# A change to a kernel

A Trainium2 kernel in raw Bass. Each change is traced through the code before it is run; then its result is given, and at the end why.

## The inputs

From the reference program:

~~~python
D_MODEL = 1024
BATCH = 1
SEQ = 2048
DEPTH = 1
N_MIXERS = 2
NORM_EPS = 1e-6
GLA_HEADS = 4
GLA_DK = D_MODEL // 2
GLA_DV = D_MODEL
GLA_DK_HEAD = GLA_DK // GLA_HEADS
GLA_DV_HEAD = GLA_DV // GLA_HEADS
GLA_RANK = 16
GLA_TAU = 16.0
GLA_CHUNK = 64
GLA_IN = 2 * GLA_DK + GLA_DV + GLA_RANK + GLA_DV
DSW_HEADS = 16
DSW_HEAD_DIM = D_MODEL // DSW_HEADS
DSW_WIDTH = DSW_HEADS * DSW_HEAD_DIM
DSW_GROUPS = ((128, 1), (512, 4), (2048, 16))
N_GROUPS = len(DSW_GROUPS)
DSW_IN = N_GROUPS * 3 * DSW_WIDTH + DSW_WIDTH
REL_BUCKETS = 32
REL_MAX_DIST = 2048
CTX_LEN = 256
GRID_W = 64
D_MIX = D_MODEL
D_ATTN = D_MIX // 2
D_CONV = D_MIX - D_ATTN
HEAD_DIM = 64
N_Q_HEADS = D_ATTN // HEAD_DIM
N_KV_HEADS = 2
GROUP = N_Q_HEADS // N_KV_HEADS
ROPE_AXIS_DIM = HEAD_DIM // 2
ROPE_THETA = 10000.0
Q_BLOCK = 128
CONV_WIDTH = 31
CONV_PAD = (CONV_WIDTH - 1) // 2
EPS = 1e-6
Q_LO, Q_HI = 0, D_ATTN
K_LO, K_HI = Q_HI, Q_HI + N_KV_HEADS * HEAD_DIM
D_IN = ZC_HI
def setup_inputs(seed=0):
    out = dict(first_inputs(seed))
    for name, value in second_inputs(seed + 1).items():
        if name != "x":
            out[name + "_2"] = value
    return out
def setup_inputs(seed=0):
    import zlib
    import numpy as np
    out = dict(_drawn_inputs(seed))
    spreads = {}
    factors = {'ctx_2': 8.0,
     'b_mod_2': 4.063,
     'norm_w_2': 3.521,
     'q_norm_w_2': 8.0,
     'k_norm_w_2': 8.0,
     'conv_b_2': 8.0,
     'conv_ln_w_2': 4.416,
     'conv_ln_b_2': 8.0,
     'b_pw_2': 8.0}
    for name, (base, spread) in spreads.items():
        noise = np.random.default_rng([zlib.crc32(name.encode()), seed]).standard_normal(out[name].shape)
        drawn = base * np.exp(spread * noise) if base else spread * noise
        out[name] = __import__('jax').numpy.asarray(drawn.astype(out[name].dtype))
    for name, factor in factors.items():
        out[name] = (out[name] * factor).astype(out[name].dtype)
    return out
~~~

## The kernel

This version passes the check below. Parts that the changes do not touch are left out, as marked.

~~~python
from contextlib import ExitStack
import numpy as np
import concourse.bass as bass
from concourse import mybir
F32 = mybir.dt.float32
F32R = mybir.dt.float32r
U32 = mybir.dt.uint32
ALU = mybir.AluOpType
ACT = mybir.ActivationFunctionType
AX_X = mybir.AxisListType.X
ds = bass.ds
P = 128
SEQ, D = 2048, 1024
KT = D // P
TB = 512
NB = SEQ // TB
NT = TB // P
EPS = 1e-6
UP = 1
GLA_H, GLA_DK, GLA_DV, RANK, CHUNK = 4, 128, 256, 16, 64
# ... lines 21 to 39 left out
def pools(nc, ctx, phase):
    def sb(name, shape, dt=F32):
        return ctx.enter_context(nc.sbuf_tensor(f"{phase}_{name}", shape, dt))
    def ps(name, shape, dt=F32):
        return ctx.enter_context(nc.psum_tensor(f"{phase}_{name}", shape, dt))
    made = []
    starters = (nc.sync, nc.scalar, nc.vector, nc.gpsimd, nc.tensor)
    def sem(name):
        made.append(nc.alloc_semaphore(f"{phase}_{name}"))
        starters[len(made) % len(starters)].sem_inc(made[-1], UP)
        return made[-1]
    ctx.callback(lambda: clear(nc, made))
    return sb, ps, sem
def modulation(nc, d, keep):
    with ExitStack() as ctx:
        sb, ps, sem = pools(nc, ctx, "mod")
# ... lines 56 to 159 left out
def gla_block(nc, d, keep):
    NPROJ = 24
    NW = NPROJ + KT
# ... lines 163 to 169 left out
    with ExitStack() as ctx:
        sb, ps, sem = pools(nc, ctx, "gla")
# ... lines 172 to 202 left out
        ones = sb("ones", [P, P])
# ... lines 204 to 206 left out
        T = [ps(f"bank_t{i}", [P, TB]) for i in range(2)]
# ... lines 208 to 216 left out
        consts, glr_split, cleared = sem("consts"), sem("glr_split"), sem("cleared")
# ... lines 218 to 245 left out
        with nc.Block() as block:
            @block.sync
            def _(sp):
# ... lines 249 to 253 left out
                def load_raw(n):
                    g, col0 = n // 4, P * (n % 4)
                    src, at = (w_in, g * TB) if g < 4 else (w_in, g * TB + RANK) if g < 6 else (w_out, (g - 6) * TB)
# ... lines 257 to 507 left out
            def _(act):
# ... lines 509 to 528 left out
                def shift_x(b, chunks):
                    act.wait_ge(qs_dve, UP + b * 8)
                    act.wait_ge(qs_pool, UP + b * 8)
                    for c in chunks:
                        act.wait_ge(xt, UP + b * 8 + c + 1)
                        act.activation(turned_x(c), XB[c % 2][:], ACT.Identity, bias=modv[:, 0, c:c + 1],
                                       scale=gains[:, 0, c:c + 1]).then_inc(hf, 1)
# ... lines 536 to 563 left out
                for b in range(0, NB):
                    act.wait_ge(glr_done, UP + b + 1)
                    act.activation(glr_t[:], T[0][0:RANK, :], ACT.Copy).then_inc(glr_copied, 1)
                    for j in range(8):
# ... lines 568 to 570 left out
                        act.activation(qk[:, j // 4, j % 4, :], G[j % 2][:], ACT.Copy,
                                       scale=float(GLA_DK) ** -0.5 if j < 4 else 1.0).then_inc(proj_out, 1)
# ... lines 573 to 657 left out
            def _(dve):
# ... lines 659 to 703 left out
                for b in range(0, NB):
                    if b:
                        norm_x1(b - 1)
                    for j in range(8):
# ... lines 708 to 710 left out
                        dve.tensor_copy(v_tok[:, :, tok(j)], T[j % 2][:].rearrange("p (t i) -> p t i", t=NT)).then_inc(v_copied, 1)
                        if j == 2:
                            dve.wait_ge(zstep, UP + b * 3 + 3)
                            dve.scalar_tensor_tensor(eb[:], zb[:], 0.0, eb[:], ALU.min, ALU.subtract).then_inc(la, 1)
                            dve.wait_ge(la, UP + b + 1)
                        if j == 3:
                            for h in range(GLA_H):
                                dve.tensor_tensor_scan(zb[:, h, :], reset[:], eb[:, h, :], 0.0, ALU.mult, ALU.add).then_inc(scan, 1)
# ... lines 719 to 721 left out
                    def mask_scores(t):
# ... lines 723 to 725 left out
                        dve.copy_predicated(att[:], sel[:].rearrange("p (h i) -> p h i", h=1).broadcast_to([P, GLA_H, P]),
# ... lines 727 to 731 left out
                    for t in range(PER):
                        u = b * PER + t
                        dve.wait_ge(exps, UP + u * 5 + 5)
                        for h in range(GLA_H):
                            dve.wait_ge(kv, UP + u * 4 + 2 + h // 2 * 2)
                            dve.scalar_tensor_tensor(s_mid[:, h, :], s_in[:, t % 2, h, :], dec[:, h, 0:1], kv_at(h, 0),
                                                     ALU.mult, ALU.add).then_inc(smid, 1)
                        for h in range(GLA_H):
                            dve.wait_ge(smid, UP + u * 4 + h + 1)
                            dve.scalar_tensor_tensor(s_in[:, 1 - t % 2, h, :], s_mid[:, h, :], dec[:, h, 1:2], kv_at(h, 1),
                                                     ALU.mult, ALU.add).then_inc(snew, 1)
# ... lines 743 to 745 left out
                        dve.tensor_scalar(ost[:, 1, :], ost[:, 0, :], 1.0 / GLA_DV, EPS, ALU.mult, ALU.add).then_inc(oms, 1)
# ... lines 747 to 750 left out
                        for i in range(2):
# ... lines 752 to 760 left out
                            dve.scalar_tensor_tensor(xr[:, r, :], tmp[:, 4 + r % 2, :], 1.0, G[r % 2][:], ALU.add, ALU.mult).then_inc(r_done, 1)
                    def rest_of_y(c):
                        dve.wait_ge(y_hi, UP + b * 8 + c + 1)
                        dve.tensor_tensor(a_lo[:, c, :], xr[:, c, :], a_hi[:, c, :].bitcast(F32), ALU.subtract).then_inc(y_lo, 1)
# ... lines 765 to 769 left out
                    def add_squares(c):
# ... lines 771 to 775 left out
                        dve.tensor_tensor(eb[:, 3, :], tmp[:, 0, :] if c == 1 else eb[:, 3, :], tmp[:, c % 2, :], ALU.add).then_inc(sq_added, 1)
                    def add_x(c):
                        dve.wait_ge(proj, UP + b * NW + NPROJ + c + 1)
                        dve.wait_ge(xr_copied, UP + b * 8 + c + 1)
                        dve.scalar_tensor_tensor(o_t[:, c, :], G[c % 2][:], modv[:, 0, 16 + c:17 + c], tmp[:, 2 + c % 2, :],
                                                 ALU.mult, ALU.add).then_inc(x1, 1)
# ... lines 782 to 795 left out
KEYS, CTX = SEQ + 256, 256
TAPS, PAD = 31, 15
LAG = 16
CONV_AT = TB + LAG
def projections(nc, d, keep):
    NW = 22
# ... lines 802 to 807 left out
    with ExitStack() as ctx:
        sb, ps, sem = pools(nc, ctx, "proj")
# ... lines 810 to 814 left out
        w_lo = [sb(f"w_lo{s}", [P, KT, P], F32R) for s in range(RING)]
        UB = 2 * LAG
        conv_in = sb("conv_in", [P, NCH, UB + SEQ + PAD])
# ... lines 818 to 824 stand in the diff
        conv_rows = qraw[0:TAPS, 4, :]
# ... lines 826 to 834 stand in the diff
        h_landed, hsq, hadded, nsum, nms, nln, nrs0, nstep, hm, u_done_hi, u_done = (
# ... lines 836 to 843 stand in the diff
        vraw = qraw[:, 5, :]
        vout = vraw.rearrange("p (t i) -> p t i", t=NT)
        hms, hrs, ht = sb("hms", [P, TB]), sb("hrs", [P, TB]), sb("ht", [P, TB])
# ... lines 847 to 852 stand in the diff
        x_ctx = conv_acc[:].rearrange("p c n -> p (c n)")[:, 0:NC * D].rearrange("p (t n) -> p t n", t=NC)
        u_ctx = qsin
        u_ctx_hi, u_ctx_lo = u_hi[1][:, :, 0:CTX], u_lo[1][:, :, 0:CTX]
        k_ctx, k_sq = qraw[:, 0, 0:CTX], qraw[:, 0, CTX:2 * CTX]
        k_ms, k_rs = qraw[:, 1, 0:CTX], qraw[:, 1, CTX:2 * CTX]
        k_t, v_ctx = qraw[:, 2, 0:CTX], qraw[:, 2, CTX:2 * CTX]
# ... lines 859 to 865 stand in the diff
        ck_done, cv_done, ck_read, cv_read, ck_sum, ck_ms, ck_ln, ck_rs0, ck_step, ck_out, cv_turned, cv_out, ctx_stored = (
            sem(n) for n in ("ck_done", "cv_done", "ck_read", "cv_read", "ck_sum", "ck_ms", "ck_ln", "ck_rs0", "ck_step", "ck_out",
                             "cv_turned", "cv_out", "ctx_stored"))
# ... lines 869 to 871 left out
        def add_h(eng, b, k):
# ... lines 873 to 875 left out
            eng.tensor_tensor(hrs[:], hsquare[0][:] if k == 1 else hrs[:], hsquare[k % 2][:], ALU.add).then_inc(hadded, 1)
# ... lines 877 to 879 left out
        with nc.Block() as block:
            @block.sync
            def _(sp):
# ... lines 883 to 898 stand in the diff
                        if j == 4 and b:
                            sp.wait_ge(taps, UP + b * NTAP)
                            sp.dma_start(conv_y[:, 2:4, ds(b * TB, TB)], conv_acc[:, 2:4, 0:TB]).then_inc(conv_stored[1], 16)
                        if j == 17:
                            sp.wait_ge(taps, UP + b * NTAP + NTAP // 2)
                            sp.dma_start(conv_y[:, 0:2, ds((b + 1) * TB, window(b))], conv_acc[:, 0:2, 0:window(b)]).then_inc(conv_stored[0], 16)
                        if j == 20 and b + 2 < NB:
                            sp.wait_ge(u_done, UP + b * 8 + 16)
                            sp.dma_start(hbuf[:], h1t[:, :, ds((b + 2) * TB, TB)]).then_inc(h_landed, 16)
# ... lines 908 to 924 stand in the diff
                    sp.wait_ge(conv_stored[p], UP + 16 * NB)
                sp.wait_ge(q_stored, UP + 16 * 5 * NB)
                sp.wait_ge(v_stored, UP + 16 * NB)
# ... lines 928 to 930 left out
                sp.wait_ge(ctx_stored, UP + 32)
            @block.gpsimd
            def _(pool):
# ... lines 934 to 939 stand in the diff
                            if j == 4:
# ... lines 941 to 958 stand in the diff
                def sum_h(b):
                    pe.wait_ge(nms, UP + b)
                    pe.wait_ge(hadded, UP + (b + 1) * (KT - 1))
                    pe.matmul(BN[:], ones[:], hrs[:], start=True, stop=True).then_inc(nsum, 1)
                def turn_ctx():
                    pe.wait_ge(x_n, UP + NC)
                    for c in range(KT):
                        if c >= 2:
                            pe.wait_ge(x_u, UP + c - 1)
                        bank = (BV, BQ)[c % 2]
# ... lines 969 to 971 left out
                def project_ctx():
                    for slot, bank, done in ((2, BK, ck_done), (3, BX, cv_done)):
                        pe.wait_ge(pair_landed[slot], UP + 32)
                        for k in range(KT):
                            pe.wait_ge(x_lo, UP + k + 1)
                            for n, (w, u) in enumerate(((w_hi[slot], u_ctx_hi), (w_hi[slot], u_ctx_lo), (w_lo[slot], u_ctx_hi))):
                                last = pe.matmul(bank[:, 0:CTX], w[:, k, :], u[:, k, :], start=(k == 0 and n == 0),
                                                 stop=(k == KT - 1 and n == 2))
                        last.then_inc(done, 1)
                def finish_ctx():
                    pe.wait_ge(ones_landed, UP + 16)
                    pe.wait_ge(ck_read, UP + 1)
                    pe.matmul(BQ[:, 0:CTX], head_ones[:], k_sq, start=True, stop=True).then_inc(ck_sum, 1)
                    pe.wait_ge(cv_read, UP + 1)
                    for t in range(NC):
                        last = pe.transpose(BV[:, P * t:P * (t + 1)], v_ctx[:, P * t:P * (t + 1)], ident[:])
# ... lines 988 to 991 left out
                def turn(b, j):
# ... lines 993 to 1004 left out
                        if 9 <= j < 14:
                            i = j - 9
                            pe.wait_ge(q_sq, UP + b * 5 + i + 1)
                            if i == 0:
                                pe.wait_ge(q_step, UP + b * 4)
# ... lines 1010 to 1023 stand in the diff
                            pe.wait_ge(cv_out, UP + 1)
                            for t in range(NT):
                                last = pe.transpose(BV[:, P * t:P * (t + 1)], vraw[:, P * t:P * (t + 1)], ident[:])
# ... lines 1027 to 1036 left out
            def _(act):
# ... lines 1038 to 1041 left out
                def rsqrt_h(b):
# ... lines 1043 to 1045 left out
                    act.activation(hrs[:], hrs[:], ACT.Exp, scale=-0.5).then_inc(nrs0, 1)
# ... lines 1047 to 1053 left out
                def shift_ctx(c):
# ... lines 1055 to 1057 left out
                    act.activation(u_ctx[:, c % 2, 0:CTX], (BV, BQ)[c % 2][:, 0:CTX], ACT.Identity, bias=modv[:, 2, c:c + 1],
                                   scale=gains[:, 2, c:c + 1]).then_inc(x_u, 1)
# ... lines 1060 to 1071 left out
                act.activation(x_st[:, 2, :], x_st[:, 2, :], ACT.Exp, scale=-0.5).then_inc(x_rs0, 1)
# ... lines 1073 to 1080 left out
                act.wait_ge(conv_w_turned, UP + 1)
                act.activation(conv_w[:].rearrange("p c k -> p (c k)"), BS[:, 0:4 * TAPS], ACT.Copy, scale=0.5).then_inc(conv_w_done, 1)
                act.wait_ge(conv_w_done, UP + 1)
                act.activation(spare[:], conv_w[:, 0, 0:1], ACT.Copy).then_inc(evac, 1)
# ... lines 1085 to 1090 stand in the diff
                act.wait_ge(cv_done, UP + 1)
                act.activation(v_ctx, BX[:, 0:CTX], ACT.Copy).then_inc(cv_read, 1)
                for n in range(2, RING):
                    load_pair(n)
                for b in range(NB):
                    for j in range(NW):
                        if b == 0 and j == 3:
                            act.wait_ge(cv_turned, UP + 1)
                            act.activation(v_ctx_out, BV[:, 0:CTX].rearrange("p (t i) -> p t i", t=NC), ACT.Copy).then_inc(cv_out, 1)
# ... lines 1100 to 1102 left out
                            act.activation(k_rs, k_rs, ACT.Exp, scale=-0.5).then_inc(ck_rs0, 1)
                        if b == 0 and j == 8:
                            act.wait_ge(ctx_stored, UP + 32)
                        if j == 14:
                            act.wait_ge(q_sum, UP + b * 5 + 5)
# ... lines 1108 to 1113 stand in the diff
                            if j == 4:
                                act.wait_ge(h_landed, UP + b * 16 + 32)
                                act.wait_ge(nstep, UP + b * 4 + 4)
# ... lines 1117 to 1121 left out
                        if j < 8:
# ... lines 1123 to 1126 left out
                            if j % 2 == 0:
                                act.activation(ga[:, j // 2 % 2, :], G[0][:], ACT.Copy).then_inc(evac, 1)
                            else:
                                act.activation(gt[:, j // 2 % 2, :], G[1][:], ACT.Tanh, scale=0.5).then_inc(evac, 1)
                        elif j < 13:
                            i = j - 8
                            if i == 0:
                                act.wait_ge(q_sum, UP + b * 5)
                                act.wait_ge(q_stored, UP + b * 80)
                            else:
                                act.wait_ge(q_sum, UP + b * 5 + i)
                            act.activation(qsq[:], G[j % 2][:], ACT.Square).then_inc(q_sq, 1)
                            act.activation(qraw[:, i, :], G[j % 2][:], ACT.Copy).then_inc(evac, 1)
                        elif j == 13:
                            act.wait_ge(v_stored, UP + b * 16)
                            act.activation(vraw, G[j % 2][:], ACT.Copy).then_inc(evac, 1)
                        else:
# ... lines 1144 to 1148 left out
                            act.activation(ga[:, i % 2, :], G[j % 2][:], ACT.Copy).then_inc(zraw, 1)
                            act.activation(gt[:, i % 2, :], G[j % 2][:], ACT.Tanh, scale=0.5).then_inc(evac, 1)
                        if j == 9 and b + 1 < NB:
                            rsqrt_h(b + 1)
                        if j == 16:
                            act.wait_ge(vt, UP + b + 1)
                            act.activation(vout, BV[:].rearrange("p (t i) -> p t i", t=NT), ACT.Copy).then_inc(v_out, 1)
            @block.vector
            def _(dve):
                def mean_h(b):
                    dve.wait_ge(nsum, UP + b + 1)
                    dve.tensor_scalar(hms[:], BN[:], 1.0 / D, EPS, ALU.mult, ALU.add).then_inc(nms, 1)
# ... lines 1161 to 1166 left out
                def rest_u(b, k):
                    dve.wait_ge(u_done_hi, UP + b * 8 + k + 1)
                    dve.scalar_tensor_tensor(u_lo[b % 2][:, k, :], hbuf[:, k, :], modv[:, 1, k:k + 1], u_hi[b % 2][:, k, :].bitcast(F32),
                                             ALU.add, ALU.subtract).then_inc(u_done, 1)
                def tap(b, m):
                    c, k = m // (2 * TAPS) * 2 + m % 2, m % (2 * TAPS) // 2
                    src = conv_in[:, c, ds(b * TB + (UB - LAG - PAD + k), window(b))]
                    acc = conv_acc[:, c, 0:window(b)]
                    if k == 0:
                        dve.tensor_scalar(acc, src, conv_w[:, c, 0:1], None, ALU.mult).then_inc(taps, 1)
# ... lines 1177 to 1182 stand in the diff
                    dve.tensor_copy(u_ctx_hi[:, c, :], u_ctx[:, c % 2, 0:CTX]).then_inc(x_hi, 1)
                    dve.wait_ge(x_hi, UP + c + 1)
                    dve.tensor_tensor(u_ctx_lo[:, c, :], u_ctx[:, c % 2, 0:CTX], u_ctx_hi[:, c, :].bitcast(F32), ALU.subtract).then_inc(x_lo, 1)
                dve.wait_ge(x_sq, UP + NC)
                dve.tensor_scalar(x_st[:, 1, :], x_st[:, 0, :], 1.0 / D, EPS, ALU.mult, ALU.add).then_inc(x_ms, 1)
# ... lines 1188 to 1205 left out
                for b in range(NB):
                    for j in range(NW):
                        if j < 8 and j % 2:
                            dve.wait_ge(evac, UP + b * NW + j + 2)
                            dst = conv_in[:, j // 2, ds(b * TB + UB, TB)]
                            dve.scalar_tensor_tensor(dst, gt[:, j // 2 % 2, :], 1.0, ga[:, j // 2 % 2, :], ALU.add, ALU.mult).then_inc(glu, 1)
                        if b == 0 and j == 2:
                            dve.wait_ge(ck_sum, UP + 1)
                            dve.tensor_scalar(k_ms, BQ[:, 0:CTX], 1.0 / HD, EPS, ALU.mult, ALU.add).then_inc(ck_ms, 1)
# ... lines 1215 to 1220 left out
                        if j == 14:
                            dve.wait_ge(q_rs0, UP + b + 1)
                            dve.scalar_tensor_tensor(qt[:], BS[0:NHD, :], EPS, qrs[:], ALU.add, ALU.mult).then_inc(q_step, 1)
                            dve.wait_ge(q_step, UP + b * 4 + 1)
# ... lines 1225 to 1245 stand in the diff
                            rs_h(b + 1)
                        if 11 <= j < 11 + KT and b + 1 < NB:
                            scale_h(b + 1, j - 11)
                        if 12 <= j < 12 + KT and b + 1 < NB:
                            rest_u(b + 1, j - 12)
                        if j >= 14:
# ... lines 1252 to 1255 left out
                            dve.scalar_tensor_tensor(zout[:, i % 2, :], gt[:, i % 2, :], 1.0, ga[:, i % 2, :], ALU.add, ALU.mult).then_inc(z_done, 1)
# ... lines 1257 to 1260 left out
                        for m in range(done, done + TAPS_OF_TURN[j]):
                            if m == CARRIED + NTAP // 2:
                                dve.wait_ge(glu, UP + b * 4 + 4)
                                dve.wait_ge(conv_stored[1], UP + 16 * b)
                            if m >= CARRIED:
# ... lines 1266 to 1271 stand in the diff
    NKT = KEYS // P
    NPR = NKT // 2
    POOL_ADDS = 6
# ... lines 1275 to 1279 left out
    PIECES = [(qt, n) for qt in range(NT) for n in range(-(-KEYS // TB))]
    NP = len(PIECES)
    PIECES_OF_TURN = [0, 0, 4, 0, 4, 0, 0, 0, 0, 4, 4, 0, 0, 0, 4, 0, 0, 0]
    TURN_PIECES = [list(range(sum(PIECES_OF_TURN[:kt]), sum(PIECES_OF_TURN[:kt + 1]))) for kt in range(NKT)]
    assert sum(PIECES_OF_TURN) == NP
    with ExitStack() as ctx:
        sb, ps, sem = pools(nc, ctx, "att")
# ... lines 1287 to 1291 left out
        ones = sb("ones", [P, P])
# ... lines 1293 to 1303 left out
        S = [ps(f"bank_s{i}", [P, TB]) for i in range(SBANKS)]
        M = [ps(f"bank_m{i}", [P, TB]) for i in range(MBANKS)]
        O = ps("bank_o", [P, TB])
# ... lines 1307 to 1336 left out
        with nc.Block() as block:
            @block.sync
            def _(sp):
                sp.dma_start(ones[:], d["ones"]).then_inc(ones_landed, 16)
                def load_q(i, s):
                    row, col = (i // NB) * HD, (i % NB) * TB
                    for half in range(2):
                        sp.dma_start(q_raw[s][HD * half:HD * (half + 1), :], d["qt"][ds(row, HD), ds(col, TB)]).then_inc(q_landed[s], 16)
                def copy_q(i, s):
                    sp.wait_ge(q_hi_done, UP + i + 1)
                    need(sp, s_done, (i - 1) * NKT)
                    for dst in (q_a[s], q_b[s]):
                        sp.dma_start(dst[0:HD, :].bitcast(F32), q_c[s][0:HD, :].bitcast(F32)).then_inc(q_copied[s], 16)
                load_q(0, 0)
                for g in range(NKV):
                    for half in range(2):
                        sp.dma_start(k_raw[g][HD * half:HD * (half + 1), :], d["kt"][HD * g:HD * (g + 1), :]).then_inc(k_landed[g], 16)
# ... lines 1354 to 1360 left out
                def body(i, s, g, before, after):
# ... lines 1362 to 1366 left out
                    if before is not None:
                        sp.wait_ge(o_done, UP + i)
                        sp.dma_start(d["att"][ds(((i - 1) // NB) * HD, HD), ds(((i - 1) % NB) * TB, TB)], o_out[:]).then_inc(o_stored, 16)
# ... lines 1370 to 1390 left out
            def _(pe):
                def piece(i, s, g, p):
                    qt, n = PIECES[p]
# ... lines 1394 to 1511 left out
            def _(dve):
# ... lines 1513 to 1516 left out
                def reduce(i, p):
                    qt, n = PIECES[p]
# ... lines 1519 to 1582 left out
def output(nc, d, keep):
    NC = 4
    TILES = NC + KT
    with ExitStack() as ctx:
        sb, ps, sem = pools(nc, ctx, "out")
# ... lines 1588 to 1604 left out
        ones = sb("ones", [P, P])
# ... lines 1606 to 1608 left out
        T = [ps(f"bank_t{i}", [P, TB]) for i in range(2)]
        BM, BV = ps("bank_m", [P, TB]), ps("bank_v", [P, TB])
# ... lines 1611 to 1627 left out
        with nc.Block() as block:
            @block.sync
            def _(sp):
# ... lines 1631 to 1633 left out
                for n in range(NWT):
# ... lines 1635 to 1638 left out
                    if n < 2:
                        src = d["w_pw_2"].rearrange("(k p) n -> p k n", p=P)[:, 2 * n:2 * n + 2, :]
                        dst = w_raw[n % 4].rearrange("p (k n) -> p k n", k=2)
                    else:
                        src, dst = d["w_out_2"][P * (n - 2):P * (n - 1), :], w_raw[n % 4]
# ... lines 1644 to 1723 left out
            def _(act):
# ... lines 1725 to 1755 left out
                def round_w(n):
                    act.wait_ge(w_landed[n % 4], UP + 16 * (n // 4) + 16)
                    if n < 2:
                        act.activation(wp_hi[:, 2 * n:2 * n + 2, :], w_raw[n % 4].rearrange("p (k n) -> p k n", k=2), ACT.Copy,
                                       scale=0.5).then_inc(w_hi_done, 1)
# ... lines 1761 to 1793 left out
            def _(dve):
                def bias_y(b):
                    dve.wait_ge(y_landed, UP + 16 * b + 16)
                    for k in range(NC):
                        dve.tensor_scalar(y[:, k, :], y[:, k, :], col("conv_b_2", k), None, ALU.add).then_inc(biased, 1)
                    for k in range(1, NC):
# ... lines 1800 to 1804 left out
                        dve.tensor_tensor(acc[:], y[:, 0, :] if k == 1 else acc[:], y[:, k, :], ALU.add).then_inc(y_added, 1)
                def centre_y(b):
                    dve.wait_ge(mean_sum, UP + b + 1)
                    for k in range(NC):
                        dve.scalar_tensor_tensor(y[:, k, :], BM[:], -1.0 / TB, y[:, k, :], ALU.mult, ALU.add).then_inc(centred, 1)
                def add_squares(b):
                    for k in range(1, NC):
# ... lines 1812 to 1814 left out
                        dve.tensor_tensor(acc[:], sq[:] if k == 1 else acc[:], (sq, th)[k % 2][:], ALU.add).then_inc(sq_added, 1)
                def var_y(b):
                    dve.wait_ge(var_sum, UP + b + 1)
                    dve.tensor_scalar(sq[:], BV[:], 1.0 / TB, EPS, ALU.mult, ALU.add).then_inc(var_done, 1)
# ... lines 1819 to 1824 left out
                def swish_y(b):
                    for k in range(NC):
                        dve.wait_ge(tanh_done, UP + 4 * b + k + 1)
                        dve.tensor_scalar(y[:, k, :], y[:, k, :], col("conv_ln_b_2", k), None, ALU.add).then_inc(shifted, 1)
                        dve.wait_ge(shifted, UP + 4 * b + k + 1)
                        dve.scalar_tensor_tensor(y[:, k, :], th[:], 1.0, y[:, k, :], ALU.add, ALU.mult).then_inc(swished, 1)
                def rest_y(b):
                    for k in range(NC):
                        dve.wait_ge(c_hi_done, UP + 4 * b + k + 1)
                        dve.tensor_tensor(c_lo[:, k, :], y[:, k, :], c_hi[:, k, :].bitcast(F32), ALU.subtract).then_inc(c_lo_done, 1)
                def rest_f(b, k):
                    dve.wait_ge(f_hi_done, UP + 8 * b + k + 1)
                    dve.tensor_tensor(f_lo[:, k, :], z[:, k, :], f_hi[:, k, :].bitcast(F32), ALU.subtract).then_inc(f_lo_done, 1)
# ... lines 1838 to 1840 left out
                for n in range(2):
                    dve.wait_ge(w_hi_done, UP + n + 1)
                    dve.scalar_tensor_tensor(wp_lo[:, 2 * n:2 * n + 2, :], w_raw[n % 4].rearrange("p (k n) -> p k n", k=2), 0.5,
                                             wp_hi[:, 2 * n:2 * n + 2, :].bitcast(F32), ALU.mult, ALU.subtract).then_inc(wp_lo_done, 1)
# ... lines 1845 to 1850 left out
                with dve.Fori(0, NB) as b:
# ... lines 1852 to 1858 left out
                    for j in range(NC):
                        dve.wait_ge(prod, UP + TILES * b + j + 1)
                        dve.scalar_tensor_tensor(z[:, NC + j, :], G[j % 2][:], col("b_pw_2", j), z[:, NC + j, :], ALU.add, ALU.mult).then_inc(gated, 1)
# ... lines 1862 to 1864 left out
                    for c in range(KT):
                        dve.wait_ge(prod, UP + TILES * b + NC + c + 1)
                        dve.scalar_tensor_tensor(h1[:, c, :], G[c % 2][:], half_gate[:, c:c + 1], h1[:, c, :], ALU.mult, ALU.add).then_inc(x_out, 1)
# ... lines 1868 to 1879 left out
SCRATCH = {"h1t": (D, SEQ), "qt": (512, SEQ), "kt": (P, KEYS), "vtok": (KEYS, P), "za": (512, SEQ), "zc": (512, SEQ),
# ... lines 1881 to 1884 left out
def program(nc, d, phases=PHASES):
    with ExitStack() as ctx:
        keep = {"ident": ctx.enter_context(nc.sbuf_tensor("ident_sb", [P, P], F32)),
                "cols": ctx.enter_context(nc.sbuf_tensor("cols", [P, P], F32)),
                "modv": ctx.enter_context(nc.sbuf_tensor("modv", [P, 3, 24], F32)),
                "gains": ctx.enter_context(nc.sbuf_tensor("gains", [P, 3, 8], F32)),
                "half_gn": ctx.enter_context(nc.sbuf_tensor("half_gn", [P, 2], F32))}
        for phase in phases:
            phase(nc, d, keep)
def shape_constants():
# ... lines 1895 to 1906 stand in the diff
    angle = place * freqs[i % 16][:, None].astype(np.float32)
# ... lines 1908 to 1917 stand in the diff
_LEADING_ONE = [n for n in _INS if n not in ("final_g", "c_ctx_2")]
def kernel(**inputs):
    import concourse.bacc as bacc
# ... lines 1921 to 1923 left out
    for name in _INS:
        a = np.ascontiguousarray(inputs[name])
# ... lines 1926 to 1936 left out
    return np.asarray(result.results[0]["out_0"]).reshape(1, SEQ, D)
~~~

## The check

Each version is built for the chip and then run in the instruction-level simulator with its race detector on. The run must end, and the outputs must be finite and agree with the reference within bounds. A version can fail by a data race, a semaphore race, a deadlock, NaN or inf, wrong values, a read of memory that it has not written, or a refusal by the build. The simulator fills memory that was never written with NaN and refuses most reads of bytes that still belong to an earlier tile. The race detector takes semaphore waits and drains, with what follows from them, as order. Queue order serves between TensorE's matmuls and transposes, except in the row-tile case below; on another engine it does not order a compute instruction's write after an earlier compute instruction's read, whatever the distance. It also counts as data races, when nothing orders them, two engines on one PSUM bank and 32-partition quadrant, reads included; two matmuls from different row tiles of one tiling mode into one bank and quadrant; and two Pool instructions in which different Q7 cores both read or both write the same 16 partitions, the cores being counted from each operand's start partition. A wait on an engine's compute instruction covers its earlier compute instructions. Most reads of SBUF or PSUM bytes last written under another tensor's name are refused, padding included.

## Change 1, to the kernel above

~~~diff
--- before.py
+++ after.py
@@ -818,7 +818,7 @@
         CW = TB + LAG
         conv_acc = sb("conv_acc", [P, NCH, CW])
         conv_w = sb("conv_w", [P, 4, TAPS])
-        rot_t, ones = sb("rot_t", [P, P]), sb("ones", [P, P])
+        ones = sb("ones", [P, P])
         cos, sin = sb("cos", [P, TB]), sb("sin", [P, TB])
         ga, gt = sb("ga", [P, 2, TB]), sb("gt", [P, 2, TB])
         qraw = sb("qraw", [P, 6, TB])
@@ -826,9 +826,13 @@
         qsq = sb("qsq", [P, TB])
         NHD = 10
         qrs, qt, eps = sb("qrs", [NHD, TB]), sb("qt", [NHD, TB]), sb("eps", [NHD, 1])
-        head_sum, head_spread = sb("head_sum", [P, 5, NHD]), sb("head_spread", [NHD, 5, P])
+        head_sum = sb("head_sum", [P, 5, NHD])
+        NSP = 32 + NHD
+        head_spread = sb("head_spread", [NSP, 5, P], F32R)
+        qrs_parts = sb("qrs_parts", [NSP, TB], F32R)
+        spread_raw = qraw[0:NSP, 2:4, :].rearrange("p a b -> p (a b)")[:, 0:5 * P]
         G = [ps(f"bank_g{i}", [P, TB]) for i in range(2)]
-        BN, BS, BR, BV, BQ = (ps(n, [P, TB]) for n in ("bank_n", "bank_s", "bank_r", "bank_v", "bank_q"))
+        BN, BS, BV, BQ = (ps(n, [P, TB]) for n in ("bank_n", "bank_s", "bank_v", "bank_q"))
         consts, cleared, conv_w_turned, conv_w_done = (sem(n) for n in ("consts", "cleared", "conv_w_turned", "conv_w_done"))
         pair_landed = [sem(f"pair_landed{s}") for s in range(RING)]
         proj, evac = sem("proj"), sem("evac")
@@ -836,8 +840,8 @@
             sem(n) for n in ("h_landed", "hsq", "hadded", "nsum", "nms", "nln", "nrs0", "nstep", "hm", "u_done_hi", "u_done"))
         glu, taps = sem("glu"), sem("taps")
         conv_stored = [sem(f"conv_stored{p}") for p in range(NCH // 2)]
-        q_sq, q_sum, q_ln, q_rs0, q_step, q_spread, q_n, q_rot, q_sin, q_cos, q_done, q_stored, cs_landed = (
-            sem(n) for n in ("q_sq", "q_sum", "q_ln", "q_rs0", "q_step", "q_spread", "q_n", "q_rot", "q_sin", "q_cos", "q_done", "q_stored", "cs_landed"))
+        q_sq, q_sum, q_ln, q_rs0, q_step, q_hi, q_lo, q_spread, q_n, q_sin, q_cos, q_done, q_stored, cs_landed = (
+            sem(n) for n in ("q_sq", "q_sum", "q_ln", "q_rs0", "q_step", "q_hi", "q_lo", "q_spread", "q_n", "q_sin", "q_cos", "q_done", "q_stored", "cs_landed"))
         vt, v_out, v_stored, z_done = (sem(n) for n in ("vt", "v_out", "v_stored", "z_done"))
         z_stored = [sem(f"z_stored{i}") for i in range(2)]
         zout = sb("zout", [P, 2, TB])
@@ -847,6 +851,8 @@
         hsquare = (ht, hms)
         spare = sb("spare", [P, 1])
         qsin = sb("qsin", [P, 2, TB])
+        q_swapped = [sem(f"q_swapped{i}") for i in range(2)]
+        spread_ready = sem("spread_ready")
         zraw = sem("zraw")
         NC = CTX // P
         CTX_TILES = (12, 13)
@@ -859,7 +865,7 @@
         v_ctx_out = qraw[:, 3, 0:CTX].rearrange("p (t i) -> p t i", t=NC)
         head_ones = sb("head_ones", [P, P])
         x_st = sb("x_st", [P, 4, NC])
-        BK, BX = BR, ps("bank_x", [P, TB])
+        BK, BX = (ps(n, [P, TB]) for n in ("bank_k", "bank_x"))
         ones_landed = sem("ones_landed")
         x_landed, x_sq, x_ms, x_ln, x_rs0, x_step, x_n, x_t, x_u, x_hi, x_lo = (
             sem(n) for n in ("x_landed", "x_sq", "x_ms", "x_ln", "x_rs0", "x_step", "x_n", "x_t", "x_u", "x_hi", "x_lo"))
@@ -883,16 +889,31 @@
                 sp.dma_start(x_ctx, d["ctx_2"].rearrange("(t p) n -> p t n", p=P)).then_inc(x_landed, 16)
                 sp.dma_start(hbuf[:], h1t[:, :, 0:TB]).then_inc(h_landed, 16)
                 sp.dma_start(head_ones[:], d["head_ones"]).then_inc(ones_landed, 16)
-                for dst, src in ((rot_t, "rot_t"), (head_sum, "head_sum"), (head_spread, "head_spread"), (ones, "ones"), (conv_rows, "conv_w_2")):
-                    sp.dma_start(dst[:], d[src]).then_inc(consts, 16)
+                for dst, src in ((head_sum[:], "head_sum"), (spread_raw, "head_spread"), (ones[:], "ones"), (conv_rows, "conv_w_2")):
+                    sp.dma_start(dst, d[src]).then_inc(consts, 16)
                 sp.wait_ge(u_done, UP + 8)
                 sp.dma_start(hbuf[:], h1t[:, :, TB:2 * TB]).then_inc(h_landed, 16)
                 sp.wait_ge(cv_out, UP + 1)
                 sp.dma_start(vtok[:, 0:NC, :], v_ctx_out).then_inc(ctx_stored, 16)
                 sp.wait_ge(ck_out, UP + 1)
                 sp.dma_start(d["kt"][:, 0:CTX], k_ctx).then_inc(ctx_stored, 16)
+                def swap_q(b, i):
+                    n = b * 5 + i
+                    sp.wait_ge(q_n, UP + n + 1)
+                    if n >= 2:
+                        sp.wait_ge(q_done, UP + n - 1)
+                    for g in range(0, P, 32):
+                        for to, of in ((g, g + 16), (g + 16, g)):
+                            sp.dma_start(qsin[to:to + 16, n % 2, :], qraw[of:of + 16, i, :]).then_inc(q_swapped[n % 2], 16)
+                def store_q(b, i):
+                    sp.wait_ge(q_done, UP + b * 5 + i + 1)
+                    dst = (d["qt"][P * i:P * (i + 1), ds(b * TB, TB)] if i < 4 else
+                           d["kt"][:, ds(b * TB + CTX, TB)])
+                    sp.dma_start(dst, qraw[:, i, :]).then_inc(q_stored, 16)
                 for b in range(NB):
-                    sp.wait_ge(q_done, UP + b * 5)
+                    if b:
+                        for i in range(1, 5):
+                            store_q(b - 1, i)
                     for dst, src in ((cos, "cos"), (sin, "sin")):
                         sp.dma_start(dst[:], d[src][:, ds(b * TB, TB)]).then_inc(cs_landed, 16)
                     for j in range(NW):
@@ -908,17 +929,17 @@
                         if j == 16:
                             sp.wait_ge(v_out, UP + b + 1)
                             sp.dma_start(vtok[:, ds(b * NT + CTX // P, NT), :], vout).then_inc(v_stored, 16)
+                        if 16 <= j < 21:
+                            swap_q(b, j - 16)
                         if j >= 14:
                             i = j - 14
                             sp.wait_ge(z_done, UP + b * 8 + i + 1)
                             dst = d["za" if i < 4 else "zc"][P * (i % 4):P * (i % 4 + 1), ds(b * TB, TB)]
                             sp.dma_start(dst, zout[:, i % 2, :]).then_inc(z_stored[i % 2], 16)
-                        if j >= 18:
-                            for i in ((j - 18,) if j < NW - 1 else (3, 4)):
-                                sp.wait_ge(q_done, UP + b * 5 + i + 1)
-                                dst = (d["qt"][P * i:P * (i + 1), ds(b * TB, TB)] if i < 4 else
-                                       d["kt"][:, ds(b * TB + CTX, TB)])
-                                sp.dma_start(dst, qraw[:, i, :]).then_inc(q_stored, 16)
+                        if j == NW - 1:
+                            store_q(b, 0)
+                for i in range(1, 5):
+                    store_q(NB - 1, i)
                 sp.wait_ge(taps, UP + NB * NTAP)
                 sp.dma_start(conv_y[:, 2:4, NB * TB:NB * TB + CW], conv_acc[:, 2:4, :]).then_inc(conv_stored[1], 16)
                 for p in range(NCH // 2):
@@ -934,6 +955,15 @@
                 pool.memset(eps[:], EPS).then_inc(cleared, 1)
                 pool.memset(conv_in[:, :, 0:UB], 0.0).then_inc(cleared, 1)
                 pool.memset(conv_in[:, :, UB + SEQ:UB + SEQ + PAD], 0.0).then_inc(cleared, 1)
+                def turn_q(b, i):
+                    n = b * 5 + i
+                    if i == 0:
+                        pool.wait_ge(cs_landed, UP + b * 32 + 32)
+                    pool.wait_ge(q_swapped[n % 2], UP + 128 * (n // 2 + 1))
+                    pool.tensor_tensor(qraw[:, i, :], qraw[:, i, :], cos[:], ALU.mult).then_inc(q_cos, 1)
+                    pool.wait_ge(q_sin, UP + n + 1)
+                    pool.wait_ge(q_cos, UP + n + 1)
+                    pool.tensor_tensor(qraw[:, i, :], qraw[:, i, :], qsin[:, n % 2, :], ALU.add).then_inc(q_done, 1)
                 for b in range(NB):
                     for j in range(NW):
                         if 4 <= j < 4 + KT // 2 and b + 1 < NB:
@@ -941,18 +971,12 @@
                                 pool.wait_ge(u_done, UP + b * KT + KT)
                             for k in range(max(2 * (j - 4), 1), 2 * (j - 4) + 2):
                                 add_h(pool, b + 1, k)
-                        if 17 <= j < 22:
-                            i = j - 17
-                            if i == 0:
-                                pool.wait_ge(cs_landed, UP + b * 32 + 32)
-                            pool.wait_ge(q_rot, UP + b * 5 + i + 1)
-                            pool.tensor_tensor(qraw[:, i, :], qraw[:, i, :], cos[:], ALU.mult).then_inc(q_cos, 1)
-                            pool.wait_ge(q_sin, UP + b * 5 + i + 1)
-                            pool.wait_ge(q_cos, UP + b * 5 + i + 1)
-                            pool.tensor_tensor(qraw[:, i, :], qraw[:, i, :], qsin[:, i % 2, :], ALU.add).then_inc(q_done, 1)
+                        if 18 <= j < 22:
+                            turn_q(b, j - 18)
+                    turn_q(b, 4)
             @block.tensor
             def _(pe):
-                pe.wait_ge(consts, UP + 80)
+                pe.wait_ge(consts, UP + 64)
                 for c in range(4):
                     last = pe.transpose(BS[:, TAPS * c:TAPS * (c + 1)], conv_rows[:, P * c:P * (c + 1)], ident[0:TAPS, 0:TAPS])
                 last.then_inc(conv_w_turned, 1)
@@ -1010,14 +1034,10 @@
                             pe.matmul(BS[0:NHD, :], head_sum[:, i, :], qsq[:], start=(i == 0), stop=(i == 4)).then_inc(q_sum, 1)
                         if 15 <= j < 20:
                             i = j - 15
-                            pe.wait_ge(q_step, UP + b * 4 + 4)
+                            pe.wait_ge(spread_ready, UP + 2)
+                            pe.wait_ge(q_lo, UP + b + 1)
                             pe.wait_ge(q_n, UP + b * 5 + i)
-                            pe.matmul(BQ[:], head_spread[:, i, :], qrs[:], start=True, stop=True).then_inc(q_spread, 1)
-                        if 16 <= j < 21:
-                            i = j - 16
-                            pe.wait_ge(q_n, UP + b * 5 + i + 1)
-                            pe.wait_ge(q_sin, UP + b * 5 + i)
-                            pe.matmul(BR[:], rot_t[:], qraw[:, i, :], start=True, stop=True).then_inc(q_rot, 1)
+                            pe.matmul(BQ[:], head_spread[:, i, :], qrs_parts[:], start=True, stop=True).then_inc(q_spread, 1)
                         if j == 15:
                             pe.wait_ge(evac, UP + b * NW + 15)
                             pe.wait_ge(v_out, UP + b)
@@ -1085,6 +1105,9 @@
                 act.wait_ge(cleared, UP + 3)
                 for k in range(KT):
                     round_u(0, k)
+                act.wait_ge(consts, UP + 64)
+                act.activation(head_spread[:].rearrange("p a b -> p (a b)"), spread_raw, ACT.Copy).then_inc(spread_ready, 1)
+                act.activation(qrs_parts[:], ones[0:NSP, 0:1].broadcast_to([NSP, TB]), ACT.Copy, scale=0.0).then_inc(spread_ready, 1)
                 act.wait_ge(ck_done, UP + 1)
                 act.activation(k_sq, BK[:, 0:CTX], ACT.Square).then_inc(ck_read, 1)
                 act.activation(k_ctx, BK[:, 0:CTX], ACT.Copy).then_inc(ck_read, 1)
@@ -1108,6 +1131,11 @@
                             act.activation(qrs[:], BS[0:NHD, :], ACT.Ln, bias=eps[:]).then_inc(q_ln, 1)
                             act.wait_ge(q_ln, UP + b + 1)
                             act.activation(qrs[:], qrs[:], ACT.Exp, scale=-0.5).then_inc(q_rs0, 1)
+                        if j == 15:
+                            act.wait_ge(q_step, UP + b * 4 + 4)
+                            act.wait_ge(q_spread, UP + b * 5)
+                            act.wait_ge(spread_ready, UP + 2)
+                            act.activation(qrs_parts[0:NHD, :], qrs[:], ACT.Copy).then_inc(q_hi, 1)
                         if 12 <= j < 12 + KT and b + 1 < NB:
                             round_u(b + 1, j - 12)
                         if 4 <= j < 4 + KT // 2 and b + 1 < NB:
@@ -1177,6 +1205,12 @@
                     else:
                         dve.wait_ge(taps, UP + b * NTAP + m - 1)
                         dve.scalar_tensor_tensor(acc, src, conv_w[:, c, k:k + 1], acc, ALU.mult, ALU.add).then_inc(taps, 1)
+                def turned_by_sin(b, i):
+                    n = b * 5 + i
+                    if i == 0:
+                        dve.wait_ge(cs_landed, UP + b * 32 + 32)
+                    dve.wait_ge(q_swapped[n % 2], UP + 128 * (n // 2 + 1))
+                    dve.tensor_tensor(qsin[:, n % 2, :], qsin[:, n % 2, :], sin[:], ALU.mult).then_inc(q_sin, 1)
                 at_qw, at_kw = VROWS["q_norm_w_2"][0], VROWS["k_norm_w_2"][0]
                 def split_ctx(c):
                     dve.wait_ge(x_u, UP + c + 1)
@@ -1225,21 +1259,18 @@
                             dve.scalar_tensor_tensor(qt[:], qt[:], -0.5, qrs[:], ALU.mult, ALU.mult).then_inc(q_step, 1)
                             dve.wait_ge(q_step, UP + b * 4 + 2)
                             dve.scalar_tensor_tensor(qrs[:], qt[:], 1.5, qrs[:], ALU.add, ALU.mult).then_inc(q_step, 2)
+                        if j == 15:
+                            dve.wait_ge(q_hi, UP + b + 1)
+                            dve.tensor_tensor(qrs_parts[32:NSP, :], qrs[:], qrs_parts[0:NHD, :].bitcast(F32), ALU.subtract).then_inc(q_lo, 1)
                         if 16 <= j < 21:
                             i = j - 16
                             dve.wait_ge(q_spread, UP + b * 5 + i + 1)
                             at = at_qw if i < 4 else at_kw
                             dve.scalar_tensor_tensor(qraw[:, i, :], qraw[:, i, :], cols[:, at:at + 1], BQ[:], ALU.mult, ALU.mult).then_inc(q_n, 1)
-                        if 17 <= j < 22:
-                            i = j - 17
-                            if i == 0:
-                                dve.wait_ge(cs_landed, UP + b * 32 + 32)
-                            dve.wait_ge(q_rot, UP + b * 5 + i + 1)
-                            if i < 2:
-                                dve.wait_ge(q_done, UP + b * 5)
-                            else:
-                                dve.wait_ge(q_done, UP + b * 5 + i - 1)
-                            dve.tensor_tensor(qsin[:, i % 2, :], BR[:], sin[:], ALU.mult).then_inc(q_sin, 1)
+                        if 18 <= j < 22:
+                            turned_by_sin(b, j - 18)
+                        if j == 0 and b:
+                            turned_by_sin(b - 1, 4)
                         if j == 9 and b + 1 < NB:
                             mean_h(b + 1)
                         if j == 11 and b + 1 < NB:
@@ -1266,6 +1297,7 @@
                                 tap(b, m - CARRIED)
                             elif b:
                                 tap(b - 1, NTAP - CARRIED + m)
+                turned_by_sin(NB - 1, 4)
                 for m in range(NTAP - CARRIED, NTAP):
                     tap(NB - 1, m)
 def attention(nc, d, keep):
@@ -1895,12 +1927,7 @@
     i = np.arange(P)
     sel = ((i[:, None] <= i[None, :]) & (i[:, None] // CHUNK == i[None, :] // CHUNK)).astype(np.uint32)
     reset = np.broadcast_to((np.arange(TB) % CHUNK != 0).astype(np.float32), (P, TB)).copy()
-    rot = np.zeros((P, P), np.float32)
-    for m in range(P):
-        if m % 32 < 16:
-            rot[m + 16, m] = -1.0
-        else:
-            rot[m - 16, m] = 1.0
+    sign = np.where(i % 32 < 16, -1.0, 1.0).astype(np.float32)
     freqs = np.float32(10000.0) ** (-np.arange(0, 32, 2, dtype=np.float32) / np.float32(32))
     t = np.arange(SEQ)
     place = np.where((i % HD < 32)[:, None], (t // 64)[None, :], (t % 64)[None, :]).astype(np.float32)
@@ -1908,10 +1935,13 @@
     n = np.arange(5)
     head_of = 2 * n[None, :] + (i // HD)[:, None]
     head_sum = (head_of[:, :, None] == np.arange(10)[None, None, :]).astype(np.float32) / np.float32(HD)
-    head_spread = (np.arange(10)[:, None, None] == head_of.T[None, :, :]).astype(np.float32)
+    spread = (np.arange(10)[:, None, None] == head_of.T[None, :, :]).astype(np.float32)
+    head_spread = np.zeros((42, 5, P), np.float32)
+    head_spread[0:10], head_spread[32:42] = spread, spread
+    head_spread = head_spread.reshape(42, 5 * P)
     head_ones = (i[:, None] // HD == i[None, :] // HD).astype(np.float32)
     return {"ident": np.eye(P, dtype=np.float32), "sel": sel, "reset": reset, "ones": np.ones((P, P), np.float32),
-            "rot_t": rot, "head_ones": head_ones, "head_sum": head_sum, "head_spread": head_spread, "cos": np.cos(angle), "sin": np.sin(angle)}
+            "head_ones": head_ones, "head_sum": head_sum, "head_spread": head_spread, "cos": np.cos(angle), "sin": np.sin(angle) * sign[:, None]}
 _INS = ["x", "ctx_2", "c", "c_2", "c_ctx_2", "ada_w", "ada_b", "norm_g", "gla_w_in", "gla_w_alpha", "gla_b_alpha", "gla_norm_g",
         "gla_w_out", "final_g", "w_mod_2", "b_mod_2", "norm_w_2", "w_in_2", "q_norm_w_2", "k_norm_w_2", "conv_w_2", "conv_b_2",
         "conv_ln_w_2", "conv_ln_b_2", "w_pw_2", "b_pw_2", "w_out_2"]
~~~

### Trace

**Step 1. Hunks in order.**
- `rot_t` removed. `head_spread` becomes [42,5,128] F32R; `qrs_parts` [42,512] F32R is new. `spread_raw` is a view of `qraw` slots 2 and 3, partitions 0..41.
- Bank `BR` goes; `BK` gets a bank of its own.
- Semaphores: `q_rot` goes; `q_hi`, `q_lo`, `q_swapped[2]`, `spread_ready` arrive.
- SP: four constant loads instead of five, one of them into `spread_raw`; `swap_q`, `store_q`; the stores move.
- Pool: `turn_q`, with item 4 after the j loop.
- PE: `consts` threshold 64; the spread matmul takes `qrs_parts`; the rotation matmul is removed.
- ACT: startup copies into `head_spread` and `qrs_parts`; the high part at j == 15.
- DVE: low part at j == 15; `turned_by_sin` at j 18..21, at the next block's j == 0, and at the end.
- Host: sign folded into `sin`; `head_spread` (42, 640).

**Step 2. Banks and counts.** G takes 2, BN, BS, BV, BQ take 4, BK and BX take 2: eight banks, each [128,512] fp32 = 2 KiB. That fits. Four constant loads give 64, and both `consts` waits say 64. SBUF gains about 2 KiB for `qrs_parts` and loses `rot_t`; growth is small.

**Step 3. Does the rotation keep its value?** The old matmul gave row m the value -in[m+16] for m % 32 < 16, and in[m-16] otherwise. `swap_q` writes `qsin[g:g+16]` from `qraw[g+16:...]` and the reverse, and `sign` is -1 on the first 16 of each 32. Same numbers.

**Step 4. The split of `qrs`.** ACT writes rows 0..9 rounded; DVE writes rows 32..41 as `qrs` minus those. Both DVE inputs start at partition 0, the output at 32, a legal quadrant start. Rows 10..31 are zeroed by the `scale=0.0` copy of `ones`, which was loaded before the `consts` wait passes. `head_spread` holds the 0/1 matrix in both row groups, exact in F32R, so the sum is high plus low. ACT's later write of rows 0..9 waits `spread_ready` UP+2 and, for b = 1, `q_spread` UP+5, so PE has finished reading. The DVE write follows `q_hi`. ACT reads `qrs` at j == 15 and rewrites it at j == 14 of the next block: the `q_sum` wait there comes from PE after its `q_lo` wait of the earlier block, and `q_lo` follows `q_hi`. Ordered.

**Step 5. `qsin` slots and `q_swapped`.** For n = 0 the eight DMAs bring `q_swapped[0]` to UP+128; DVE and Pool wait UP+128. n = 2 is issued after `q_done` UP+1, item 0 done, and Pool had waited `q_sin` 0 first. It then reaches UP+256. For n = 19: slot 1, threshold UP+1280, ten groups of 128. Only one group per semaphore is in flight. The cos multiply in place waits for the swap to land, so the DMA read of `qraw` is finished before that write.

**Step 6. Could the new waits form a cycle?** SP at j = 18 runs `swap_q(b,2)`: it needs `q_n` of item 2 (DVE j = 18) and `q_done` of item 0, which needs `q_sin` 0 (DVE j = 18) and swap 0 (SP j = 16). At j = 20 the swap of item 4 needs `q_done` of item 2, from DVE and Pool j = 20. At the next block's start SP waits for item 4; DVE supplies its sine product at j == 0, Pool after its own j loop. Nothing there waits on SP's later work. For the last block DVE does it after the loop, before the remaining taps. `cos` and `sin` are reloaded only after `store_q(b-1, 4)`, and that `q_done` lies behind both readers. No cycle.

**Step 7. Who else uses the bytes of `spread_raw`?** The view covers slot 2 columns 0..511 and slot 3 columns 0..127, partitions 0..41. Other names there: `k_t` = slot 2, 0:256; `v_ctx` = slot 2, 256:512; `v_ctx_out` = slot 3, 0:256. The reader is ACT: `act.activation(head_spread[:]..., spread_raw, ACT.Copy).then_inc(spread_ready, 1)`.

`v_ctx_out` is written after `cv_turned`, and PE waited `cv_read`, an ACT increment later than the spread copy, so that write is covered. `k_t` belongs to the work that follows `ck_sum`, and PE waited `ck_read` before that matmul, also later than the copy. Covered too.

**Step 8. `v_ctx`.** The ACT stream runs:
1. copy reading `spread_raw`, +1 `spread_ready`
2. write of `qrs_parts`, +1 `spread_ready`
3. `act.wait_ge(ck_done, UP + 1)`, then writes of `k_sq` and `k_ctx`
4. `act.wait_ge(cv_done, UP + 1)`, then `act.activation(v_ctx, BX[:, 0:CTX], ACT.Copy)`

Item 4 writes slot 2 columns 256..511 on all partitions; item 1 reads the same columns on partitions 0..41. This is a write after an earlier read on ACT, which queue order does not settle under the check. Does either wait carry the order? `ck_done` and `cv_done` come from `project_ctx` on PE, whose waits are `pair_landed[slot]` and `x_lo`. `x_lo` comes from DVE's `split_ctx` after `x_u` and `x_hi`; `x_u` comes from `shift_ctx` on ACT. Could `shift_ctx` stand after the spread copy? The ACT lines from `round_u(0, k)` down to the `v_ctx` write are all printed and hold no `shift_ctx`, and its bank products must precede `ck_done`; so it is earlier. The pair loads for slots 2 and 3 used here must also be earlier, since the next `load_pair` stands after the `v_ctx` write.

**Step 9. Any other route?** `spread_ready` is waited on by PE only at j = 15 and by ACT only at j == 15, both far later. The first later ACT increment, `ck_read`, is waited on in `finish_ctx`, which also needs `cv_read`, the increment of the `v_ctx` write itself; so it cannot precede that write. No wait between the read and the write covers the read. The old version had no ACT reader of slot 2 there, so it had no such pair.

**Step 10. Weighing.** Arithmetic, counts, banks and the swap pipeline close. The unordered pair is the ACT read of `spread_raw` against the ACT write of `v_ctx`, and it stands on every schedule at startup, ahead of the block loop. The forecast is that the race detector reports a data race on `qraw` slot 2. The remaining doubt is PE's unprinted startup lines, which could hold a further wait.

Verdict before the run: it fails with a data race (chance of passing: 14 in 100).

### Result

The version failed with a data race.

~~~text
RaceCondition: Single-core race (core 0)
WRITE(proj_qraw) without proper synchronization with prior op READ(proj_qraw) which is Activation instruction #696, but this WRITE is only synchronized with Activation instructions through #693.
Prior Instruction I-12591 : ACT Activation wait:S[proj_consts]>=65 out=[dt.float32r@proj_head_spread_set:[[640, 42], [1, 640]]] in=[dt.float32@proj_qraw_set+1024:[[3072, 42], [1, 640]], 0, 1, 0] func=ActivationFunctionType.Copy  update:S[proj_spread_ready]++1
Current Instruction I-12597 : ACT Activation wait:S[proj_cv_done]>=2 out=[dt.float32@proj_qraw_set+1280:[[3072, 128], [1, 256]]] in=[dt.float32@proj_bank_x_set:[[512, 128], [1, 256]], 0, 1, 0] func=ActivationFunctionType.Copy  update:S[proj_cv_read]++1
~~~

## Trying a fix

Steps 8 and 9 found this fault: I-12591 is the read of `spread_raw` (Activation #696), I-12597 the write of `v_ctx`, ordered only through #693. Offset 1280 lies inside 1024 to 1663. The repair tried supplies a wait on `spread_ready` before that write.

~~~diff
--- before.py
+++ after.py
@@ -1113,4 +1113,5 @@
                 act.activation(k_ctx, BK[:, 0:CTX], ACT.Copy).then_inc(ck_read, 1)
                 act.wait_ge(cv_done, UP + 1)
+                act.wait_ge(spread_ready, UP + 2)
                 act.activation(v_ctx, BX[:, 0:CTX], ACT.Copy).then_inc(cv_read, 1)
                 for n in range(2, RING):
~~~

Both increments of `spread_ready` stand on earlier ACT instructions, so `UP + 2` is reachable, makes no cycle and covers the read before `v_ctx` is written. No increment of it comes later, and no space is added. The writes of `v_ctx_out` and `k_t` already follow through PE. What remains is a second fault that the early stop hid, in the swap pipeline, the two-row-group matmul or a left-out line; the printed waits there close. Chance of passing: 85 in 100.

The patched version passed the check.

The patched version passed, though it was not run on a chip. The run confirms that the `spread_ready` wait closes the race and that no second one hides behind it. The patch cures the fault, since the write now waits for the read's own increment; `UP + 2` also holds the `v_ctx` write for the `qrs_parts` write. The forecast's word on `v_ctx_out` and `k_t` rests partly on left-out lines.

## Why change 1 failed

The rule that decides the case is the check's: on an engine other than TensorE, queue order does not order a compute instruction's write after an earlier compute instruction's read. Before the change `head_spread` was loaded by DMA into its own tensor, so these columns had no such ACT read.

On a chip, harm is unlikely: the Trainium skill (TensorE page) calls ACT strict FIFO, and its ScalarE page gives about 93 ns of overlap between back-to-back ACTIVATEs, while three activations stand between this pair. No chip run is shown.

The trace in hindsight. The trace's forecast was right, and step 8 decided it.

Step 9 has two false reasons. "waited on by PE only at j = 15": the wait stands under `if 15 <= j < 20`, so j is 15 to 19. "so it cannot precede that write": in `finish_ctx` the `ck_read` wait and the `ck_sum` matmul come before `pe.wait_ge(cv_read, UP + 1)`. What keeps them from helping is that the ACT write waits on `cv_done`, incremented in `project_ctx`, which must come before `finish_ctx` on PE, since `ck_read` itself follows `ck_done` and `cv_read` follows `cv_done`.

Steps 7 and 8 rested on left-out lines for `k_t`, the `shift_ctx` calls and the pair loads. The result settles the doubt about PE's unseen startup waits, and the pass of the patched version shows that the uses of `k_t` and `v_ctx_out` are ordered in that version.

To carry over. When a staging view is laid over a scratch buffer, list each later write to those columns, including those by the reading engine itself, and find for each a wait or a drain, direct or through other engines, that covers the read's completion.
